# A change to a kernel

A Trainium2 kernel in raw Bass. Each change is traced through the code before it is run; then its result is given, and at the end why.

## The inputs

From the reference program:

~~~python
D_MODEL = 1024
BATCH = 1
SEQ = 2048
DEPTH = 1
CHUNK = 64
MEM_LEN = 256
D_CONV = 3 * D_MODEL // 8
CONV_K = 31
D_POOL = 3 * D_MODEL // 8
POOL_WINDOWS = (2, 4, 8, 16)
N_POOL_GROUPS = len(POOL_WINDOWS)
POOL_GROUP = D_POOL // N_POOL_GROUPS
D_MEM = D_MODEL - D_CONV - D_POOL
N_MEM_HEADS = 4
MEM_HEAD_DIM = D_MEM // N_MEM_HEADS
D_MIX = D_CONV + D_POOL + D_MEM
D_IN = 2 * D_CONV + D_POOL + D_MEM
D_FF = 11 * D_MODEL // 4
FFN_K = 3
LN_EPS = 1e-5
DEEPNORM_ALPHA = (2.0 * DEPTH) ** 0.25
DEEPNORM_BETA = (8.0 * DEPTH) ** -0.25
kernel_name = "hybrid_conv_pool_memxattn_deepnorm_encoder"
_drawn_inputs = setup_inputs
def setup_inputs(seed: int = 0) -> dict:
    key = jax.random.key(seed)
    ks = jax.random.split(key, 24)
    f32 = jnp.float32
    nrm = lambda k, shape, s: jax.random.normal(k, shape, f32) * s
    L = DEPTH
    return {
        "x": nrm(ks[0], (BATCH, SEQ, D_MODEL), 1.0),
        "mem": nrm(ks[1], (BATCH, MEM_LEN, D_MODEL), 1.0),
        "ln0_g": 1.0 + nrm(ks[2], (D_MODEL,), 0.02),
        "ln0_b": nrm(ks[3], (D_MODEL,), 0.02),
        "w_in": nrm(ks[4], (L, D_MODEL, D_IN), D_MODEL ** -0.5),
        "conv_w": nrm(ks[5], (L, CONV_K, D_CONV), CONV_K ** -0.5),
        "conv_b": nrm(ks[6], (L, D_CONV), 0.02),
        "conv_ln_g": 1.0 + nrm(ks[7], (L, D_CONV), 0.02),
        "conv_ln_b": nrm(ks[8], (L, D_CONV), 0.02),
        "pool_w": nrm(ks[9], (L, N_POOL_GROUPS, POOL_GROUP, POOL_GROUP), POOL_GROUP ** -0.5),
        "pool_scale": 1.0 + nrm(ks[10], (L, D_POOL), 0.1),
        "w_mk": nrm(ks[11], (L, D_MODEL, D_MEM), D_MODEL ** -0.5),
        "w_mv": nrm(ks[12], (L, D_MODEL, D_MEM), D_MODEL ** -0.5 * DEEPNORM_BETA),
        "w_out": nrm(ks[13], (L, D_MIX, D_MODEL), D_MIX ** -0.5 * DEEPNORM_BETA),
        "ln1_g": 1.0 + nrm(ks[14], (L, D_MODEL), 0.02),
        "ln1_b": nrm(ks[15], (L, D_MODEL), 0.02),
        "w_up": nrm(ks[16], (L, D_MODEL, 2 * D_FF), D_MODEL ** -0.5),
        "ffn_conv_w": nrm(ks[17], (L, FFN_K, 2 * D_FF), FFN_K ** -0.5),
        "ffn_conv_b": nrm(ks[18], (L, 2 * D_FF), 0.02),
        "w_down": nrm(ks[19], (L, D_FF, D_MODEL), D_FF ** -0.5 * DEEPNORM_BETA),
        "ln2_g": 1.0 + nrm(ks[20], (L, D_MODEL), 0.02),
        "ln2_b": nrm(ks[21], (L, D_MODEL), 0.02),
    }
def setup_inputs(seed=0):
    import zlib
    import numpy as np
    out = dict(_drawn_inputs(seed))
    spreads = {}
    factors = {'mem': 3.846,
     'ln0_g': 2.669,
     'ln0_b': 2.992,
     'conv_b': 7.414,
     'conv_ln_g': 40.429,
     'conv_ln_b': 44.094,
     'w_mk': 4.455,
     'w_mv': 3.731,
     'ln1_g': 2.757,
     'ln1_b': 2.748,
     'ffn_conv_b': 6.926,
     'ln2_g': 8.744,
     'ln2_b': 8.128}
    for name, (base, spread) in spreads.items():
        noise = np.random.default_rng([zlib.crc32(name.encode()), seed]).standard_normal(out[name].shape)
        drawn = base * np.exp(spread * noise) if base else spread * noise
        out[name] = __import__('jax').numpy.asarray(drawn.astype(out[name].dtype))
    for name, factor in factors.items():
        out[name] = (out[name] * factor).astype(out[name].dtype)
    return out
~~~

## The kernel

This version passes the check below. Parts that the changes do not touch are left out, as marked.

~~~python
import concourse.bass as bass
from concourse import mybir
from contextlib import ExitStack
F32 = mybir.dt.float32
F32R = mybir.dt.float32r
ACT = mybir.ActivationFunctionType
ALU = mybir.AluOpType
AX = mybir.AxisListType
P = 128
D = 1024
SEQ = 2048
KT = D // P
# ... lines 13 to 21 left out
D_FF = 11 * D // 4
FFB = D_FF // P
CT = D_CONV // P
QT = D_MEM // P
JT = D_IN // P
ALPHA = 2.0 ** 0.25
# ... lines 28 to 52 left out
def input_phase(nc, a, x0_d, mix_d):
    CH = 512
# ... lines 55 to 61 left out
    with ExitStack() as ctx:
        sb = lambda n, s, d=F32: ctx.enter_context(nc.sbuf_tensor(n, s, d))
        sem = lambda n: ctx.enter_context(nc.semaphore(n))
        w_hi = sb("win_hi", [P, KT, D_IN], F32R)
        w_lo = sb("win_lo", [P, KT, D_IN], F32R)
        xt_hi = sb("x0t_hi", [P, KT, CH], F32R)
        xt_lo = sb("x0t_lo", [P, KT, CH], F32R)
        xs = sb("x_in", [P, 2, D])
# ... lines 70 to 80 left out
        g_b = sb("ln0_gb", [P, 2, D])
        cw = sb("conv_w", [P, CT, CONV_K])
        cb = sb("conv_b", [P, CT])
        ident = sb("ident0", [P, P])
# ... lines 85 to 91 left out
        x_loaded = [sem(f"x_loaded{i}") for i in range(2)]
        raw_loaded = [sem(f"win_loaded{i}") for i in range(2)]
        consts = sem("consts0")
        gb_loaded = sem("gb0_loaded")
# ... lines 96 to 105 left out
        tp_ready = sem("x0t_psum")
# ... lines 107 to 126 left out
        block = ctx.enter_context(nc.Block())
        order = [v for t in range(CT) for v in (t, CT + t)] + list(range(2 * CT, JT))
        def load_x(sp, c, u):
            if not (isinstance(c, int) and c * TT + u < 2):
                sp.wait_ge(x0_norm, c * TT + u - 1)
            sp.dma_start(xs[:, u % 2, :], a["x"][bass.ds(c * CH + u * P, P), :]).then_inc(x_loaded[u % 2], 16)
# ... lines 133 to 135 left out
        def store_mix(sp, c):
            at = c * CH if isinstance(c, int) else sp.snap(c * CH)
# ... lines 138 to 148 left out
        def _(sp):
# ... lines 150 to 157 left out
            for k in range(KT):
                if k >= 2:
                    sp.wait_ge(win_lo, k - 1)
                sp.dma_start(cp[:, k % 2, 0:D_IN], a["w_in"][k * P:(k + 1) * P, :]).then_inc(raw_loaded[k % 2], 16)
# ... lines 162 to 193 left out
        def _(pe):
            def turn(c, n):
                u, b = n // 2, n % 2
                if b == 0:
                    pe.wait_ge(x0_ready, c * TT + u + 1)
                if n >= 2:
                    pe.wait_ge(lo_done, c * 2 * TT + n - 1)
                for i in range(4):
                    k = 4 * b + i
                    last = pe.transpose(tp[:, b, i * P:(i + 1) * P], x0[:, u, k * P:(k + 1) * P], ident[:, :])
                last.then_inc(tp_ready, 1)
# ... lines 205 to 240 left out
        def _(act):
            def norm(c, u):
                act.wait_ge(ln_stats, c * TT + u + 1)
                if not isinstance(c, int):
                    act.wait_ge(x0_stored[u], 16 * c)
                    act.wait_ge(tp_ready, 2 * TT * c)
                act.activation(x0[:, u, :], xs[:, u % 2, :], ACT.Identity, bias=st[:, u, 15:16], scale=st[:, u, 14:15]).then_inc(x0_norm, 1)
            def split_hi(c, n):
                u, b = n // 2, n % 2
                act.wait_ge(tp_ready, 2 * TT * c + n + 1)
                act.activation(xt_hi[:, 4 * b:4 * b + 4, u * P:(u + 1) * P], tp[:, b, :].rearrange("p (k t) -> p k t", k=4), ACT.Copy).then_inc(hi_done, 1)
# ... lines 252 to 268 left out
            def tap_matrix(c, k):
# ... lines 270 to 274 left out
                act.activation(diag[:, k % RING, 1, :], ident[:, :], ACT.Copy, scale=cwt_lo[:, k:k + 1]).then_inc(diag_ready, 1)
            def last_tile_hi(c):
                act.wait_ge(last_gated, c + 1)
                act.wait_ge(halo_hi, c + 1)
                act.activation(glt_hi[:, HALO:HALO + CH], vg[:, 0, DT, 0:CH], ACT.Copy).then_inc(glt_hi_done, 1)
            def last_tile_out(c):
# ... lines 281 to 283 left out
                act.activation(glt_hi[:, 0:HALO], glt_hi[:, CH:CH + HALO].bitcast(F32), ACT.Copy).then_inc(halo_hi, 1)
# ... lines 285 to 288 left out
            for k in range(KT):
                act.wait_ge(raw_loaded[k % 2], 16 * (k // 2 + 1))
                act.activation(w_hi[:, k, :], cp[:, k % 2, 0:D_IN], ACT.Copy).then_inc(win_hi, 1)
            act.wait_ge(consts, 32)
            act.activation(cwt_hi[:, :], cw[:, DT, :], ACT.Copy).then_inc(taps_hi, 1)
# ... lines 294 to 311 left out
        def _(dve):
# ... lines 313 to 317 left out
            def reset():
                dve.sem_clear(chain)
                made[0] = 0
            def stats(c, u):
                dve.wait_ge(x_loaded[u % 2], 16 * (c * (TT // 2) + u // 2 + 1))
# ... lines 323 to 325 left out
            def affine(c, u):
                dve.wait_ge(x0_norm, c * TT + u + 1)
                link(dve.tensor_tensor(x0[:, u, :], x0[:, u, :], g_b[:, 0, :], ALU.mult))
                dve.tensor_tensor(x0[:, u, :], x0[:, u, :], g_b[:, 1, :], ALU.add).then_inc(x0_ready, 1)
# ... lines 330 to 335 left out
            def split_lo(c, n):
                u, b = n // 2, n % 2
                dve.wait_ge(hi_done, 2 * TT * c + n + 1)
                part = (slice(None), slice(4 * b, 4 * b + 4), slice(u * P, (u + 1) * P))
                dve.tensor_tensor(xt_lo[part], tp[:, b, :].rearrange("p (k t) -> p k t", k=4), xt_hi[part].bitcast(F32), ALU.subtract).then_inc(lo_done, 1)
# ... lines 341 to 344 left out
            def last_tile_gate(c):
                dve.wait_ge(evac, c * JT + 2 * CT)
                dve.tensor_tensor(vg[:, 0, DT, 0:CH], vg[:, 0, DT, 0:CH], vg[:, 1, DT, 0:CH], ALU.mult).then_inc(last_gated, 1)
            def last_tile_lo(c):
                dve.wait_ge(glt_hi_done, c + 1)
                dve.tensor_tensor(glt_lo[:, HALO:HALO + CH], vg[:, 0, DT, 0:CH], glt_hi[:, HALO:HALO + CH].bitcast(F32), ALU.subtract).then_inc(glt_lo_done, 1)
            def conv(c):
                done = [0] * DT
                for k in range(CONV_K):
                    if k == GATE_AT:
                        last_tile_gate(c)
                    if k == LOW_AT:
                        last_tile_lo(c)
                    for t in range(DT):
                        src = glu[:, t, k:k + CH]
                        if k == 0:
                            ins = dve.tensor_scalar(conv_of(t), src, cw[:, t, 0:1], cb[:, t:t + 1], ALU.mult, ALU.add)
                        else:
                            dve.wait_ge(chain, done[t])
                            ins = dve.scalar_tensor_tensor(out=conv_of(t), in0=src, scalar=cw[:, t, k:k + 1], in1=conv_of(t), op0=ALU.mult, op1=ALU.add)
                        if k < CONV_K - 1:
                            made[0] += 1
                            done[t] = made[0]
                            ins.then_inc(chain, 1)
                        else:
                            ins.then_inc(conv_done, 1)
            sums = (vg[:, 0, :, :], vg[:, 1, :, :])
            part = lambda x, t0, lo, hi: x[:, t0:CT, lo:hi]
# ... lines 373 to 390 left out
            def pool_end(last):
                link(last)
                link(dve.tensor_copy(rc[:, :, :], rw[:, :, :]))
                dve.tensor_tensor(cp[:, 1, :].rearrange("p (t s) -> p t s", t=CT)[:, :, 0:PH], ptmp[:, :, :], pin[:, :, PH:2 * PH], ALU.subtract).then_inc(pool_done, 1)
# ... lines 395 to 412 left out
            dve.wait_ge(gb_loaded, 32)
# ... lines 414 to 416 left out
            for k in range(KT):
                dve.wait_ge(win_hi, k + 1)
                dve.tensor_tensor(w_lo[:, k, :], cp[:, k % 2, 0:D_IN], w_hi[:, k, :].bitcast(F32), ALU.subtract).then_inc(win_lo, 1)
            dve.wait_ge(taps_hi, 1)
            dve.tensor_tensor(cwt_lo[:, :], cw[:, DT, :], cwt_hi[:, :].bitcast(F32), ALU.subtract).then_inc(taps_lo, 1)
            dve.wait_ge(consts, 32)
# ... lines 423 to 440 left out
def mixing_phase(nc, a, x0_d, mix_d, x1_d):
    CH = 256
# ... lines 443 to 445 left out
    with ExitStack() as ctx:
        sb = lambda n, s, d=F32: ctx.enter_context(nc.sbuf_tensor(n, s, d))
        sem = lambda n: ctx.enter_context(nc.semaphore(n))
# ... lines 449 to 464 left out
        g_b = sb("ln1_gb", [P, 2, D])
# ... lines 466 to 472 left out
        ident = sb("ident1", [P, P])
# ... lines 474 to 481 left out
        consts = sem("consts1")
# ... lines 483 to 497 left out
        x_loaded = [sem(f"x0_loaded{i}") for i in range(2)]
# ... lines 499 to 533 left out
        block = ctx.enter_context(nc.Block())
# ... lines 535 to 556 left out
        def store_x1(sp, c, u):
            sp.wait_ge(x1_ready, c * TT + u + 1)
            sp.dma_start(x1_d[bass.ds(c * CH + u * P, P), :], r1[:, u, :]).then_inc(x1_stored[u], 16)
        def load_x0(sp, c, u):
            if not (isinstance(c, int) and c == 0):
                sp.wait_ge(y_used, 2 * ((c - 1) * TT + u) + 2)
            sp.dma_start(xr[:, u, :], x0_d[bass.ds(c * CH + u * P, P), :]).then_inc(x_loaded[u], 16)
        @block.sync
        def _(sp):
# ... lines 566 to 568 left out
            sp.dma_start(g_b[:, 0, :], a["ln1_g"].rearrange("(o n) -> o n", o=1).to_broadcast((P, D))).then_inc(consts, 16)
            sp.dma_start(g_b[:, 1, :], a["ln1_b"].rearrange("(o n) -> o n", o=1).to_broadcast((P, D))).then_inc(consts, 16)
            sp.dma_start(cln[:, 0, :], a["conv_ln_g"]).then_inc(consts, 16)
            sp.dma_start(cln[:, 1, :], a["conv_ln_b"]).then_inc(consts, 16)
            sp.dma_start(psc[:, :], a["pool_scale"]).then_inc(consts, 16)
# ... lines 574 to 623 left out
        def _(pe):
# ... lines 625 to 638 left out
            def turn(c, u):
                pe.wait_ge(s_norm, c * TT + u + 1)
                for b in range(2):
                    if u > 0:
                        pe.wait_ge(t_lo, 2 * (c * TT + u) + b - 1)
                    for i in range(4):
                        n = 4 * b + i
                        last = pe.transpose(ps_t[:, b, i * P:(i + 1) * P], prob[:, u, n * P:(n + 1) * P], ident[:, :])
                    last.then_inc(t_ready, 1)
# ... lines 648 to 728 left out
        def _(act):
            def query_hi(c, s):
                act.wait_ge(mc_loaded[s], 16 * (c // 2 + 1) if isinstance(c, int) else 8 * (c - s) + 16)
                act.wait_ge(s_ready, c * TT)
                act.activation(q_hi[:, :, :], mc[:, s, 2 * CT:KT, :], ACT.Copy).then_inc(q_h, 1)
            def pooled_hi(c, s):
                if not (isinstance(c, int) and c < 2):
                    act.wait_ge(y_ready, (c - 1) * 2 * TT)
                act.activation(mx_hi[:, s, CT:2 * CT, :], mc[:, s, CT:2 * CT, :], ACT.Copy).then_inc(p_h, 1)
# ... lines 738 to 751 left out
            def swish(c, s):
# ... lines 753 to 757 left out
                act.activation(mx_hi[:, s, 0:CT, :], csq[:, :, :], ACT.Copy).then_inc(c_hi, 1)
            def turned_hi(c, u):
                for b in range(2):
                    act.wait_ge(t_ready, 2 * (c * TT + u) + b + 1)
                    if u == 0 and b == 0:
                        act.wait_ge(o_ready, c)
                    act.activation(pt_hi[:, 4 * b:4 * b + 4, u * P:(u + 1) * P], ps_t[:, b, :].rearrange("p (k t) -> p k t", k=4), ACT.Copy).then_inc(t_hi, 1)
            def attn_hi(c, s):
                act.wait_ge(o_ready, c + 1)
                act.activation(mx_hi[:, s, 2 * CT:KT, :], ps_o[:, :].rearrange("p (t s) -> p t s", t=QT), ACT.Copy).then_inc(o_hi, 1)
            def norm(c, u):
                act.wait_ge(ln_stats, c * TT + u + 1)
                act.activation(r1[:, u, :], r1[:, u, :], ACT.Identity, bias=st[:, u, 15:16], scale=st[:, u, 14:15]).then_inc(ln_norm, 1)
            act.wait_ge(land[0], 16)
            act.activation(memT_hi, r_memT, ACT.Copy).then_inc(prep_hi, 1)
            act.wait_ge(land[1], 16)
            act.activation(wk_hi, r_wk, ACT.Copy).then_inc(prep_hi, 1)
            act.wait_ge(land[2], 16)
            act.activation(wv_hi, r_wv, ACT.Copy).then_inc(prep_hi, 1)
            for k in range(KT):
                act.wait_ge(wo_land[k % 2], 16 * (k // 2 + 1))
                act.activation(wo_hi[:, k, :], r1[:, k % 2, :], ACT.Copy).then_inc(wo_h, 1)
# ... lines 780 to 793 left out
            act.activation(pw_hi, r_pw, ACT.Copy).then_inc(prep_hi, 1)
            for n in range(2 * CT):
# ... lines 796 to 798 left out
                act.activation(wo_hi[:, CT + ci, b * 512:(b + 1) * 512], src, ACT.Copy).then_inc(fold_hi, 1)
# ... lines 800 to 828 left out
        def _(dve):
# ... lines 830 to 834 left out
            def reset():
                dve.sem_clear(chain)
                made[0] = 0
            def query_lo(c, s):
                dve.wait_ge(q_h, c + 1)
                dve.tensor_tensor(q_lo[:, :, :], mc[:, s, 2 * CT:KT, :], q_hi[:, :, :].bitcast(F32), ALU.subtract).then_inc(q_l, 1)
                link(dve.tensor_tensor(csum[:, 0, :], mc[:, s, 0, :], mc[:, s, 1, :], ALU.add))
                dve.tensor_tensor(csum[:, 0, :], csum[:, 0, :], mc[:, s, 2, :], ALU.add).then_inc(c_sum, 1)
            def pooled_lo(c, s):
                dve.wait_ge(p_h, c + 1)
                dve.tensor_tensor(mx_lo[:, s, CT:2 * CT, :], mc[:, s, CT:2 * CT, :], mx_hi[:, s, CT:2 * CT, :].bitcast(F32), ALU.subtract).then_inc(p_l, 1)
            def maxima(c, u):
                dve.wait_ge(s_ready, c * TT + u + 1)
                link(dve.tensor_reduce(sm[:, u, 0:HEADS], ps_s[:, :, :].rearrange("p t (h m) -> p (t h) m", m=MEM), AX.X, ALU.max))
                dve.tensor_scalar(sm[:, u, HEADS:2 * HEADS], sm[:, u, 0:HEADS], -SCALE, None, ALU.mult).then_inc(s_max, 1)
# ... lines 850 to 856 left out
            def deviations(c, s):
                dve.wait_ge(c_mean, c + 1)
                mean = ps_m[:, 0:CH].rearrange("p (o s) -> p o s", o=1).to_broadcast((P, CT, CH))
                dve.tensor_tensor(mc[:, s, 0:CT, :], mc[:, s, 0:CT, :], mean, ALU.subtract).then_inc(c_dev, 1)
            def square_sum(c):
                dve.wait_ge(c_sq, c + 1)
                link(dve.tensor_tensor(csum[:, 1, :], csq[:, 0, :], csq[:, 1, :], ALU.add))
                dve.tensor_tensor(csum[:, 1, :], csum[:, 1, :], csq[:, 2, :], ALU.add).then_inc(c_sum2, 1)
            def scale_conv(c, s):
# ... lines 866 to 868 left out
                dve.tensor_tensor(mc[:, s, 0:CT, :], mc[:, s, 0:CT, :], rstd, ALU.mult).then_inc(c_scl, 1)
            def conv_lo(c, s):
                dve.wait_ge(c_hi, c + 1)
                dve.tensor_tensor(mx_lo[:, s, 0:CT, :], csq[:, :, :], mx_hi[:, s, 0:CT, :].bitcast(F32), ALU.subtract).then_inc(c_lo, 1)
            def turned_lo(c, u):
                for b in range(2):
                    dve.wait_ge(t_hi, 2 * (c * TT + u) + b + 1)
                    part = (slice(None), slice(4 * b, 4 * b + 4), slice(u * P, (u + 1) * P))
                    dve.tensor_tensor(pt_lo[part], ps_t[:, b, :].rearrange("p (k t) -> p k t", k=4), pt_hi[part].bitcast(F32), ALU.subtract).then_inc(t_lo, 1)
            def attn_lo(c, s):
                dve.wait_ge(o_hi, c + 1)
                dve.tensor_tensor(mx_lo[:, s, 2 * CT:KT, :], ps_o[:, :].rearrange("p (t s) -> p t s", t=QT), mx_hi[:, s, 2 * CT:KT, :].bitcast(F32), ALU.subtract).then_inc(o_lo, 1)
            def residual(c, n):
                u, b = n // 2, n % 2
                cols = slice(b * 512, (b + 1) * 512)
                if b == 0:
                    dve.wait_ge(x_loaded[u], 16 * (c + 1))
                    dve.wait_ge(x1_stored[u], 16 * c)
                dve.wait_ge(y_ready, 2 * TT * c + n + 1)
                dve.scalar_tensor_tensor(out=r1[:, u, cols], in0=xr[:, u, cols], scalar=ALPHA, in1=ps_y[:, b, :], op0=ALU.mult, op1=ALU.add).then_inc(y_used, 1)
# ... lines 889 to 893 left out
            def affine(c, u):
                dve.wait_ge(ln_norm, c * TT + u + 1)
                link(dve.tensor_tensor(r1[:, u, :], r1[:, u, :], g_b[:, 0, :], ALU.mult))
                dve.tensor_tensor(r1[:, u, :], r1[:, u, :], g_b[:, 1, :], ALU.add).then_inc(x1_ready, 1)
# ... lines 898 to 901 left out
            for n, (lo, raw, hi) in enumerate(((memT_lo, r_memT, memT_hi), (wk_lo, r_wk, wk_hi), (wv_lo, r_wv, wv_hi))):
                dve.wait_ge(prep_hi, n + 1)
                dve.tensor_tensor(lo, raw, hi.bitcast(F32), ALU.subtract).then_inc(prep_lo, 1)
            for k in range(KT):
                dve.wait_ge(wo_h, k + 1)
                dve.tensor_tensor(wo_lo[:, k, :], r1[:, k % 2, :], wo_hi[:, k, :].bitcast(F32), ALU.subtract).then_inc(wo_l, 1)
            dve.wait_ge(prep_zero, 6)
            for t in range(QT):
                dve.wait_ge(prep_ev, t + 1)
                for h in range(2):
                    r = slice(h * HEAD_DIM, (h + 1) * HEAD_DIM)
                    dve.tensor_tensor(kt_lo[r, t, h, :], ps_s[r, t, 0:MEM], kt_hi[r, t, h, :].bitcast(F32), ALU.subtract).then_inc(kv_lo, 1)
            for t in range(MT):
                dve.wait_ge(prep_ev, QT + t + 1)
                for h in range(2):
# ... lines 917 to 920 left out
                    dve.tensor_tensor(dst, src, hi.bitcast(F32), ALU.subtract).then_inc(kv_lo, 1)
            dve.wait_ge(land[3], 16 * len(pool_blocks))
            dve.wait_ge(consts, 80)
            for t in range(CT):
                last = dve.tensor_scalar(r_pw[:, t, :], r_pw[:, t, :], psc[:, t:t + 1], None, ALU.mult)
            last.then_inc(prep_zero, 1)
            dve.wait_ge(prep_hi, 4)
            dve.tensor_tensor(pw_lo, r_pw, pw_hi.bitcast(F32), ALU.subtract).then_inc(prep_lo, 1)
            for n in range(2 * CT):
# ... lines 930 to 932 left out
                part = (slice(None), CT + ci, slice(b * 512, (b + 1) * 512))
                dve.tensor_tensor(wo_lo[part], src, wo_hi[part].bitcast(F32), ALU.subtract).then_inc(fold_lo, 1)
            def chunk(c, s, before, before2, after=True):
                maxima(c, 0)
                deviations(c, s)
                if before2 is not None:
                    affine(before2, 1)
                normalise(c, 0)
                if before is not None:
                    residual(before, 0)
# ... lines 943 to 947 left out
                if before is not None:
                    residual(before, 1)
                    statistics(before, 0)
                turned_lo(c, 0)
                scale_conv(c, s)
                if before is not None:
                    affine(before, 0)
                    residual(before, 2)
                turned_lo(c, 1)
                conv_lo(c, s)
                pooled_lo(c, s)
                if before is not None:
                    residual(before, 3)
                    statistics(before, 1)
# ... lines 962 to 966 left out
            reset()
            with dve.Fori(1, NCH // 2 - 1) as h:
# ... lines 969 to 971 left out
                reset()
# ... lines 973 to 979 left out
            affine(NCH - 1, 0)
            residual(NCH - 1, 3)
            statistics(NCH - 1, 1)
            affine(NCH - 1, 1)
def ffn_phase(nc, a, x1_d, out):
    HT = SEQ // 2
    NT = HT // P
    NC = HT // 512
    with ExitStack() as ctx:
        sb = lambda n, s, d=F32: ctx.enter_context(nc.sbuf_tensor(n, s, d))
        sem = lambda n: ctx.enter_context(nc.semaphore(n))
# ... lines 991 to 997 stand in the diff
        wv_hi = sb("wvalue_hi", [P, KT, P], F32R)
        wv_lo = sb("wvalue_lo", [P, KT, P], F32R)
        wd_hi = sb("wdown_hi", [P, D], F32R)
        wd_lo = sb("wdown_lo", [P, D], F32R)
        h_hi = sb("hidden_hi", [P, HT], F32R)
        h_lo = sb("hidden_lo", [P, HT], F32R)
        ub_tail = sb("up_tail", [P, 2])
        ub = sb("up_out", [P, 2, 2 + HT])
        cv = sb("up_conv", [P, 2, HT])
        carry = sb("up_carry", [P, 2, FFB, 2])
        fw = sb("ffn_conv_w", [P, 2, FFB, 3])
        fb = sb("ffn_conv_b", [P, 2, FFB])
        g_b = sb("ln2_gb", [P, 2, D])
        ident = sb("ident2", [P, P])
        half = sb("rstd_consts2", [P, 2])
        st = sb("ln2_stats", [P, 2, 16])
        ps_u = ctx.enter_context(nc.psum_tensor("up_ps", [P, 2, HT], F32))
        ps_d = ctx.enter_context(nc.psum_tensor("down_ps", [P, 2, D], F32))
# ... lines 1016 to 1023 stand in the diff
        raw_loaded = [sem(f"ffn_w_loaded{i}") for i in range(3)]
        whi = [sem(f"ffn_w_hi{i}") for i in range(3)]
        wlo = [sem(f"ffn_w_lo{i}") for i in range(3)]
        up_done = sem("up_done")
        evac = [sem("gate_evac"), sem("value_evac")]
        tap0 = [sem("gate_tap0"), sem("value_tap0")]
        conv_done = [sem("gate_conv"), sem("value_conv")]
        tap1 = sem("tap1_done")
        silu_done = sem("silu_done")
        h_mul = sem("hidden_done")
        hhi = sem("hidden_hi_done")
        hlo = sem("hidden_lo_done")
        down_done = sem("down_done")
        down_free = sem("down_free")
# ... lines 1038 to 1043 left out
        out_ready = sem("out_ready")
        out_stored = sem("out_stored")
        zeroed = sem("carry_zeroed")
        chain = sem("dve_chain2")
        block = ctx.enter_context(nc.Block())
        GATE, VALUE, DOWN = 0, 1, 2
        @block.sync
        def _(sp):
            def load_w(s, i, which):
                sp.wait_ge(wlo[which], s)
                if which == DOWN:
                    src = a["w_down"][bass.ds(i * P, P), :]
# ... lines 1056 to 1090 stand in the diff
        @block.gpsimd
        def _(pool):
            build_identity(nc, pool, ident, ident_ok)
            pool.memset(half[:, 0:1], -0.5).then_inc(half_ok, 1)
            pool.memset(half[:, 1:2], EPS).then_inc(half_ok, 1)
            pool.wait_ge(half_ok, 2)
            for first, slots in ((0, (0, 0)), (NT, (0, 1))):
                with pool.Fori(0, NT // 2) as c:
                    step = [pchain, 0]
                    for n, slot in enumerate(slots):
                        pool.wait_ge(ln_var, first + c * 2 + n + 1)
                        rstd_on_pool(pool, st[:, slot, :], half, step).then_inc(ln_stats, 1)
                    pool.sem_clear(pchain)
        @block.tensor
        def _(pe):
            def turn(hf):
# ... lines 1107 to 1119 stand in the diff
                which, b = n // 2, n % 2
                w_hi, w_lo = ((wg_hi, wg_lo), (wv_hi, wv_lo))[which]
                if b == 0:
                    pe.wait_ge(wlo[which], s + 1)
                    pe.wait_ge(evac[which], s)
                tok = slice(b * 512, (b + 1) * 512)
                for k in range(KT):
                    for i, (w, x) in enumerate(exact_parts(w_hi[:, k, :], w_lo[:, k, :], xt_hi[:, k, tok], xt_lo[:, k, tok])):
                        last = pe.matmul(ps_u[:, which, tok], w, x, start=(k == 0 and i == 0), stop=(k == KT - 1 and i == 2))
                last.then_inc(up_done, 1)
            def down(s, t):
                if t == 0:
                    pe.wait_ge(hlo, s + 1)
                    pe.wait_ge(wlo[DOWN], s + 1)
                pe.wait_ge(down_free, NT * s + t + 1)
                tok = slice(t * P, (t + 1) * P)
                for b in range(2):
                    cols = slice(b * 512, (b + 1) * 512)
                    for i, (w, x) in enumerate(exact_parts(h_hi[:, tok], h_lo[:, tok], wd_hi[:, cols], wd_lo[:, cols])):
# ... lines 1139 to 1162 stand in the diff
                act.wait_ge(raw_loaded[which], 16 * (s + 1))
                if which == GATE:
                    act.wait_ge(up_done, 4 * s - 2)
                    dst = wg_hi[:, :, :].rearrange("p k c -> p (k c)")
                elif which == VALUE:
                    act.wait_ge(up_done, 4 * s)
                    dst = wv_hi[:, :, :].rearrange("p k c -> p (k c)")
                else:
                    act.wait_ge(down_done, NT * s)
                    dst = wd_hi[:, :]
                act.activation(dst, raw[:, which, :], ACT.Copy).then_inc(whi[which], 1)
            def evacuate(s, i, which):
                act.wait_ge(up_done, 4 * s + 2 * which + 2)
                act.wait_ge(conv_done[which], s)
                act.wait_ge(hlo, s)
                act.activation(ub[:, which, 2:2 + HT], ps_u[:, which, :], ACT.Copy).then_inc(evac[which], 1)
                past = carry[:, which, bass.ds(i, 1), :].rearrange("p a b -> p (a b)")
                act.activation(ub[:, which, 0:2], past, ACT.Copy).then_inc(own, 1)
                act.wait_ge(own, 1)
                act.activation(ub_tail[:, :], ub[:, which, HT:HT + 2], ACT.Copy).then_inc(own, 1)
                act.wait_ge(own, 2)
                act.activation(past, ub_tail[:, :], ACT.Copy)
                act.activation(cv[:, which, :], ub[:, which, 0:HT], ACT.Identity, scale=fw[:, which, bass.ds(i, 1), 0], bias=fb[:, which, bass.ds(i, 1)]).then_inc(tap0[which], 1)
                act.sem_clear(own)
            def silu(s):
                act.wait_ge(conv_done[GATE], s + 1)
                act.activation(cv[:, GATE, :], cv[:, GATE, :], ACT.Silu).then_inc(silu_done, 1)
            def hidden_hi(s):
# ... lines 1191 to 1202 stand in the diff
                if more:
                    weights_hi(s + 1, GATE)
                if finish is not None:
                    tile = res[:, 0, bass.ds(finish, 1), :].rearrange("p a b -> p (a b)")
# ... lines 1207 to 1236 stand in the diff
        def _(dve):
            made = [0]
            def link(ins):
                made[0] += 1
                ins.then_inc(chain, 1)
                dve.wait_ge(chain, made[0])
            def reset():
                dve.wait_ge(chain, made[0])
                dve.sem_clear(chain)
                made[0] = 0
            def weights_lo(s, which):
                dve.wait_ge(whi[which], s + 1)
                lo, hi = ((wg_lo, wg_hi), (wv_lo, wv_hi), (wd_lo, wd_hi))[which]
                if which == DOWN:
                    lo, hi = lo[:, :], hi[:, :]
                else:
                    lo, hi = lo[:, :, :].rearrange("p k c -> p (k c)"), hi[:, :, :].rearrange("p k c -> p (k c)")
                dve.tensor_tensor(lo, raw[:, which, :], hi.bitcast(F32), ALU.subtract).then_inc(wlo[which], 1)
            def conv(s, i, which):
                dve.wait_ge(tap0[which], s + 1)
                link(dve.scalar_tensor_tensor(out=cv[:, which, :], in0=ub[:, which, 1:1 + HT], scalar=fw[:, which, bass.ds(i, 1), 1],
                                              in1=cv[:, which, :], op0=ALU.mult, op1=ALU.add))
                dve.scalar_tensor_tensor(out=cv[:, which, :], in0=ub[:, which, 2:2 + HT], scalar=fw[:, which, bass.ds(i, 1), 2],
                                         in1=cv[:, which, :], op0=ALU.mult, op1=ALU.add).then_inc(conv_done[which], 1)
            def product(s):
                dve.wait_ge(silu_done, s + 1)
                dve.wait_ge(conv_done[VALUE], s + 1)
                dve.tensor_tensor(cv[:, GATE, :], cv[:, GATE, :], cv[:, VALUE, :], ALU.mult).then_inc(h_mul, 1)
# ... lines 1265 to 1272 stand in the diff
            def statistics(tile, slot):
                dve.bn_stats(st[:, slot, 0:6], tile[:, 0:512])
                link(dve.bn_stats(st[:, slot, 6:12], tile[:, 512:1024]))
                dve.bn_aggr(st[:, slot, 12:14], st[:, slot, 0:12]).then_inc(ln_var, 1)
            def affine(tile, n):
# ... lines 1278 to 1293 stand in the diff
                conv(s, i, GATE)
# ... lines 1295 to 1339 stand in the diff
                statistics(res[:, 1, t, :], t % 2)
                if t > 0:
                    affine(res[:, 1, t - 1, :], NT + t - 1)
            affine(res[:, 1, NT - 1, :], 2 * NT - 1)
def build(nc, a, out):
    x0_d = nc.dram_tensor("x0_scratch", (SEQ, D), F32).ap()
    mix_d = nc.dram_tensor("mix_scratch", (D, SEQ), F32).ap()
    x1_d = nc.dram_tensor("x1_scratch", (SEQ, D), F32).ap()
    input_phase(nc, a, x0_d, mix_d)
    mixing_phase(nc, a, x0_d, mix_d, x1_d)
    ffn_phase(nc, a, x1_d, out)
def kernel(**inputs):
# ... lines 1352 to 1357 left out
    laid = {
# ... lines 1359 to 1370 left out
        "w_up": i["w_up"][0].reshape(KT, P, 2 * FFB, P).transpose(2, 1, 0, 3).reshape(2 * FFB * P, D),
        "ffn_conv_w": by_partition(i["ffn_conv_w"][0].T, 2 * FFB).reshape(P, 2, FFB, 3),
        "ffn_conv_b": by_partition(i["ffn_conv_b"][0], 2 * FFB).reshape(P, 2, FFB),
        "w_down": i["w_down"][0],
        "ln2_g": i["ln2_g"][0], "ln2_b": i["ln2_b"][0],
# ... lines 1376 to 1382 left out
    out = nc.dram_tensor("out_x", (SEQ, D), F32, kind="ExternalOutput").ap()
    build(nc, a, out)
    r = run_bass_kernel_spmd(nc, [arrays], core_ids=[0])
    return r.results[0]["out_x"].reshape(1, SEQ, D)
~~~

## The check

Each version is built for the chip and then run in the instruction-level simulator with its race detector on. The run must end, and the outputs must be finite and agree with the reference within bounds. A version can fail by a data race, a semaphore race, a deadlock, NaN or inf, wrong values, a read of memory that it has not written, or a refusal by the build. The simulator fills memory that was never written with NaN and refuses most reads of bytes that still belong to an earlier tile.

## Change 1, to the kernel above

~~~diff
--- before.py
+++ after.py
@@ -991,7 +991,6 @@
         xt_hi = sb("x1t_hi", [P, KT, HT], F32R)
         xt_lo = sb("x1t_lo", [P, KT, HT], F32R)
         res = sb("residual", [P, 2, NT, D])
-        xs = sb("x1_in", [P, 2, D])
         raw = sb("ffn_w_raw", [P, 3, D])
         wg_hi = sb("wgate_hi", [P, KT, P], F32R)
         wg_lo = sb("wgate_lo", [P, KT, P], F32R)
@@ -1016,8 +1015,8 @@
         consts = sem("consts2")
         gb_loaded = sem("gb2_loaded")
         ident_ok = sem("ident2_ok")
-        x_loaded = [sem(f"x1_loaded{i}") for i in range(2)]
-        x_scaled = sem("x1_scaled")
+        x_loaded = [sem(f"x1_loaded{i}") for i in range(NT)]
+        x_second = sem("x1_second_half")
         tp_ready = sem("x1t_psum")
         xhi = sem("x1t_hi_done")
         xlo = sem("x1t_lo_done")
@@ -1056,35 +1055,38 @@
                 else:
                     src = a["w_up"][bass.ds((which * FFB + i) * P, P), :]
                 sp.dma_start(raw[:, which, :], src).then_inc(raw_loaded[which], 16)
-            sp.dma_start(fw[:, :, :, :], a["ffn_conv_w"]).then_inc(consts, 16)
-            sp.dma_start(fb[:, :, :], a["ffn_conv_b"]).then_inc(consts, 16)
-            for n, v in enumerate((a["ln2_g"], a["ln2_b"])):
-                sp.dma_start(g_b[:, n, :], v.rearrange("(o n) -> o n", o=1).to_broadcast((P, D))).then_inc(gb_loaded, 16)
+            def load_x(hf, t):
+                at = hf * HT + t * P
+                sp.dma_start(res[:, hf, t, :], x1_d[at:at + P, :]).then_inc(x_second if hf else x_loaded[t], 16)
             def store(hf, t):
                 at = hf * HT + t * P
                 sp.wait_ge(out_ready, hf * NT + t + 1)
                 sp.dma_start(out[bass.ds(at, P), :], res[:, hf, bass.ds(t, 1), :].rearrange("p a b -> p (a b)")).then_inc(out_stored, 16)
-            for hf in range(2):
-                s0 = hf * FFB
-                load_w(s0, 0, GATE)
-                load_w(s0, 0, VALUE)
-                for t in range(NT):
-                    sp.wait_ge(x_scaled, hf * NT + max(t - 1, 0))
-                    sp.dma_start(xs[:, t % 2, :], x1_d[hf * HT + t * P:hf * HT + (t + 1) * P, :]).then_inc(x_loaded[t % 2], 16)
-                load_w(s0, 0, DOWN)
-                early = hf * NT
-                first = 1
-                if early:
-                    for which in (GATE, VALUE, DOWN):
-                        load_w(s0 + 1, 1, which)
-                    with sp.Fori(2, early + 2) as i:
-                        for which in (GATE, VALUE, DOWN):
-                            load_w(s0 + i, i, which)
-                        store(hf - 1, i - 2)
-                    first = early + 2
-                with sp.Fori(first, FFB) as i:
-                    for which in (GATE, VALUE, DOWN):
-                        load_w(s0 + i, i, which)
+            for t in range(NT):
+                load_x(0, t)
+                if t == 1:
+                    load_w(0, 0, GATE)
+                if t == 3:
+                    load_w(0, 0, VALUE)
+            sp.dma_start(fw[:, :, :, :], a["ffn_conv_w"]).then_inc(consts, 16)
+            sp.dma_start(fb[:, :, :], a["ffn_conv_b"]).then_inc(consts, 16)
+            load_w(0, 0, DOWN)
+            for n, v in enumerate((a["ln2_g"], a["ln2_b"])):
+                sp.dma_start(g_b[:, n, :], v.rearrange("(o n) -> o n", o=1).to_broadcast((P, D))).then_inc(gb_loaded, 16)
+            for t in range(NT):
+                load_x(1, t)
+            def load_block(s, i):
+                for which in (GATE, VALUE, DOWN):
+                    load_w(s, i, which)
+            with sp.Fori(1, FFB) as i:
+                load_block(i, i)
+            load_block(FFB, 0)
+            load_block(FFB + 1, 1)
+            with sp.Fori(2, NT + 2) as i:
+                load_block(i + FFB, i)
+                store(0, i - 2)
+            with sp.Fori(NT + 2, FFB) as i:
+                load_block(i + FFB, i)
             for t in range(NT):
                 store(1, t)
             sp.wait_ge(out_stored, 16 * 2 * NT)
@@ -1107,13 +1109,16 @@
                 pe.wait_ge(evac[GATE], hf * FFB)
                 pe.wait_ge(evac[VALUE], hf * FFB)
                 for t in range(NT):
-                    pe.wait_ge(x_loaded[t % 2], 16 * (hf * (NT // 2) + t // 2 + 1))
+                    if hf == 0:
+                        pe.wait_ge(x_loaded[t], 16)
+                    elif t == 0:
+                        pe.wait_ge(x_second, 16 * NT)
                     for b in range(2):
                         if t > 1:
                             pe.wait_ge(xlo, 2 * (hf * NT + t) + b - 3)
                         for i in range(4):
                             k = 4 * b + i
-                            last = pe.transpose(ps_u[:, t % 2, b * 512 + i * P:b * 512 + (i + 1) * P], xs[:, t % 2, k * P:(k + 1) * P], ident[:, :])
+                            last = pe.transpose(ps_u[:, t % 2, b * 512 + i * P:b * 512 + (i + 1) * P], res[:, hf, t, k * P:(k + 1) * P], ident[:, :])
                         last.then_inc(tp_ready, 1)
                 pe.wait_ge(xlo, 2 * NT * (hf + 1))
             def up(s, n):
@@ -1139,24 +1144,27 @@
                         last = pe.matmul(ps_d[:, t % 2, cols], w, x, start=(i == 0), stop=(i == 2))
                 last.then_inc(down_done, 1)
             pe.wait_ge(ident_ok, 2)
-            for hf in range(2):
-                turn(hf)
-                for n in range(4):
-                    up(hf * FFB, n)
-                with pe.Fori(1, FFB) as i:
-                    s = i + hf * FFB
-                    for n in (0, 1):
-                        up(s, n)
-                    for t in (0, 1, 2):
-                        down(s - 1, t)
-                    up(s, 2)
-                    for t in (3, 4):
-                        down(s - 1, t)
-                    up(s, 3)
-                    for t in (5, 6, 7):
-                        down(s - 1, t)
-                for t in range(NT):
-                    down(hf * FFB + FFB - 1, t)
+            def block(s):
+                for n in (0, 1):
+                    up(s, n)
+                for t in (0, 1, 2):
+                    down(s - 1, t)
+                up(s, 2)
+                for t in (3, 4):
+                    down(s - 1, t)
+                up(s, 3)
+                for t in (5, 6, 7):
+                    down(s - 1, t)
+            turn(0)
+            for n in range(4):
+                up(0, n)
+            with pe.Fori(1, FFB) as s:
+                block(s)
+            turn(1)
+            with pe.Fori(FFB, 2 * FFB) as s:
+                block(s)
+            for t in range(NT):
+                down(2 * FFB - 1, t)
         @block.scalar
         def _(act):
             def weights_hi(s, which):
@@ -1191,12 +1199,15 @@
                 act.wait_ge(h_mul, s + 1)
                 act.wait_ge(down_done, NT * s)
                 act.activation(h_hi[:, :], cv[:, GATE, :], ACT.Copy).then_inc(hhi, 1)
-            act.wait_ge(consts, 32)
-            act.wait_ge(zeroed, 1)
             def normalise(hf, t, slot, n):
                 act.wait_ge(ln_stats, n + 1)
                 act.activation(res[:, hf, t, :], res[:, hf, t, :], ACT.Identity, bias=st[:, slot, 15:16], scale=st[:, slot, 14:15]).then_inc(ln_norm, 1)
-            def block(s, i, more=True, finish=None):
+            def turned_hi(hf, t):
+                for b in range(2):
+                    act.wait_ge(tp_ready, 2 * (hf * NT + t) + b + 1)
+                    act.activation(xt_hi[:, 4 * b:4 * b + 4, t * P:(t + 1) * P],
+                                   ps_u[:, t % 2, b * 512:(b + 1) * 512].rearrange("p (k t) -> p k t", k=4), ACT.Copy).then_inc(xhi, 1)
+            def block(s, i, more=True, finish=None, turning=False):
                 evacuate(s, i, GATE)
                 if finish is not None:
                     act.wait_ge(ln_stats, finish + 1)
@@ -1207,30 +1218,31 @@
                     act.activation(tile, tile, ACT.Identity, bias=st[:, 0, 15:16], scale=st[:, 0, 14:15]).then_inc(ln_norm, 1)
                 silu(s)
                 evacuate(s, i, VALUE)
+                if turning:
+                    for t in range(NT):
+                        turned_hi(1, t)
                 if more:
                     weights_hi(s + 1, VALUE)
                 weights_hi(s, DOWN)
                 hidden_hi(s)
-            for hf in range(2):
-                s0 = hf * FFB
-                act.wait_ge(raw_loaded[GATE], 16 * (s0 + 1))
-                act.wait_ge(up_done, 4 * s0)
-                act.activation(wg_hi[:, :, :].rearrange("p k c -> p (k c)"), raw[:, GATE, :], ACT.Copy).then_inc(whi[GATE], 1)
-                weights_hi(s0, VALUE)
-                for t in range(NT):
-                    for b in range(2):
-                        act.wait_ge(tp_ready, 2 * (hf * NT + t) + b + 1)
-                        act.activation(xt_hi[:, 4 * b:4 * b + 4, t * P:(t + 1) * P],
-                                       ps_u[:, t % 2, b * 512:(b + 1) * 512].rearrange("p (k t) -> p k t", k=4), ACT.Copy).then_inc(xhi, 1)
-                    act.activation(res[:, hf, t, :], xs[:, t % 2, :], ACT.Copy, scale=ALPHA).then_inc(x_scaled, 1)
-                block(s0, 0)
-                early = hf * NT
-                if early:
-                    with act.Fori(1, early + 1) as i:
-                        block(i + s0, i, finish=i - 1)
-                with act.Fori(early + 1, FFB - 1) as i:
-                    block(i + s0, i)
-                block(s0 + FFB - 1, FFB - 1, more=False)
+            for t in range(NT):
+                turned_hi(0, t)
+                if t == 3:
+                    act.wait_ge(raw_loaded[GATE], 16)
+                    act.activation(wg_hi[:, :, :].rearrange("p k c -> p (k c)"), raw[:, GATE, :], ACT.Copy).then_inc(whi[GATE], 1)
+            weights_hi(0, VALUE)
+            act.wait_ge(consts, 32)
+            act.wait_ge(zeroed, 1)
+            block(0, 0)
+            with act.Fori(1, FFB - 1) as i:
+                block(i, i)
+            block(FFB - 1, FFB - 1, turning=True)
+            block(FFB, 0)
+            with act.Fori(1, NT + 1) as i:
+                block(i + FFB, i, finish=i - 1)
+            with act.Fori(NT + 1, FFB - 1) as i:
+                block(i + FFB, i)
+            block(2 * FFB - 1, FFB - 1, more=False)
             for t in range(NT):
                 normalise(1, t, t % 2, NT + t)
         @block.vector
@@ -1265,8 +1277,12 @@
             def hidden_lo(s):
                 dve.wait_ge(hhi, s + 1)
                 dve.tensor_tensor(h_lo[:, :], cv[:, GATE, :], h_hi[:, :].bitcast(F32), ALU.subtract).then_inc(hlo, 1)
-            def add(hf, s, t):
+            def add(hf, s, t, first=False):
                 dve.wait_ge(down_done, NT * s + t + 1)
+                if first:
+                    dve.scalar_tensor_tensor(out=res[:, hf, t, :], in0=res[:, hf, t, :], scalar=ALPHA, in1=ps_d[:, t % 2, :],
+                                             op0=ALU.mult, op1=ALU.add).then_inc(down_free, 1)
+                    return
                 dve.tensor_tensor(res[:, hf, t, :], res[:, hf, t, :], ps_d[:, t % 2, :], ALU.add).then_inc(down_free, 1)
             dve.memset(carry[:, :, :, :], 0.0).then_inc(zeroed, 1)
             dve.memset(st[:, 0, 0:2], 0.0).then_inc(down_free, 2)
@@ -1278,16 +1294,14 @@
                 dve.wait_ge(ln_norm, n + 1)
                 link(dve.tensor_tensor(tile, tile, g_b[:, 0, :], ALU.mult))
                 dve.tensor_tensor(tile, tile, g_b[:, 1, :], ALU.add).then_inc(out_ready, 1)
-            def finish_before(s, i):
-                conv(s - 1, i - 1, VALUE)
+            def block(hf, s, i, before=None, more=True, finish=None, first=False):
+                conv(s - 1, i - 1 if before is None else before, VALUE)
                 product(s - 1)
                 weights_lo(s, VALUE)
                 weights_lo(s - 1, DOWN)
                 hidden_lo(s - 1)
-            def block(hf, s, i, more=True, finish=None):
-                finish_before(s, i)
                 for t in (0, 1, 2):
-                    add(hf, s - 1, t)
+                    add(hf, s - 1, t, first)
                 if finish is not None:
                     tile = res[:, 0, bass.ds(finish, 1), :].rearrange("p a b -> p (a b)")
                     statistics(tile, 0)
@@ -1295,45 +1309,48 @@
                 if more:
                     weights_lo(s + 1, GATE)
                 for t in (3, 4):
-                    add(hf, s - 1, t)
+                    add(hf, s - 1, t, first)
                 if finish is not None:
                     affine(tile, finish)
                 for t in (5, 6, 7):
-                    add(hf, s - 1, t)
-            for hf in range(2):
-                s0 = hf * FFB
-                weights_lo(s0, GATE)
-                weights_lo(s0, VALUE)
-                for t in range(NT):
-                    for b in range(2):
-                        dve.wait_ge(xhi, 2 * (hf * NT + t) + b + 1)
-                        part = (slice(None), slice(4 * b, 4 * b + 4), slice(t * P, (t + 1) * P))
-                        dve.tensor_tensor(xt_lo[part], ps_u[:, t % 2, b * 512:(b + 1) * 512].rearrange("p (k t) -> p k t", k=4),
-                                          xt_hi[part].bitcast(F32), ALU.subtract).then_inc(xlo, 1)
-                dve.wait_ge(x_scaled, NT * (hf + 1))
-                conv(s0, 0, GATE)
-                weights_lo(s0 + 1, GATE)
+                    add(hf, s - 1, t, first)
+            def turned_lo(hf, t):
+                for b in range(2):
+                    dve.wait_ge(xhi, 2 * (hf * NT + t) + b + 1)
+                    part = (slice(None), slice(4 * b, 4 * b + 4), slice(t * P, (t + 1) * P))
+                    dve.tensor_tensor(xt_lo[part], ps_u[:, t % 2, b * 512:(b + 1) * 512].rearrange("p (k t) -> p k t", k=4),
+                                      xt_hi[part].bitcast(F32), ALU.subtract).then_inc(xlo, 1)
+            for t in range(NT):
+                turned_lo(0, t)
+                if t == 3:
+                    weights_lo(0, GATE)
+            weights_lo(0, VALUE)
+            conv(0, 0, GATE)
+            weights_lo(1, GATE)
+            block(0, 1, 1, first=True)
+            reset()
+            with dve.Fori(2, FFB) as i:
+                block(0, i, i)
                 reset()
-                early = hf * NT
-                if early:
-                    dve.wait_ge(down_free, NT * FFB + 2)
-                    dve.wait_ge(gb_loaded, 32)
-                    with dve.Fori(1, early + 1) as i:
-                        block(hf, i + s0, i, finish=i - 1)
-                        reset()
-                with dve.Fori(early + 1, FFB - 1) as i:
-                    block(hf, i + s0, i)
-                    reset()
-                s = s0 + FFB - 1
-                block(hf, s, FFB - 1, more=False)
-                conv(s, FFB - 1, VALUE)
-                product(s)
-                weights_lo(s, DOWN)
-                hidden_lo(s)
-                if hf == 0:
-                    for t in range(NT):
-                        add(hf, s, t)
-                    reset()
+            for t in range(NT):
+                turned_lo(1, t)
+            block(0, FFB, 0, before=FFB - 1)
+            dve.wait_ge(down_free, NT * FFB + 2)
+            dve.wait_ge(gb_loaded, 32)
+            block(1, FFB + 1, 1, finish=0, first=True)
+            reset()
+            with dve.Fori(2, NT + 1) as i:
+                block(1, i + FFB, i, finish=i - 1)
+                reset()
+            with dve.Fori(NT + 1, FFB - 1) as i:
+                block(1, i + FFB, i)
+                reset()
+            s = 2 * FFB - 1
+            block(1, s, FFB - 1, more=False)
+            conv(s, FFB - 1, VALUE)
+            product(s)
+            weights_lo(s, DOWN)
+            hidden_lo(s)
             for t in range(NT):
                 add(1, s, t)
                 dve.wait_ge(down_free, NT * s + t + 3)
~~~

### Trace

1. The hunks in order, with NT = 8, FFB = 22, HT = 1024.
   - SBUF: `xs` (8 KiB a partition) goes.
   - Semaphores: `x_loaded` grows from 2 to 8, `x_scaled` goes, `x_second` arrives.
   - Sync: x1 is loaded straight into `res`, both halves up front; the weight and store loops become one sequence, s = 0..43.
   - `turn`: new waits; transposes read `res` instead of `xs`.
   - Tensor loop: `down` of block 21 moves into block 22, after `turn(1)`.
   - Scalar: `turned_hi`; the ALPHA copy goes; block 21 gets `turning=True`.
   - Vector `add`: `first` applies ALPHA in a `scalar_tensor_tensor` reading `ps_d`.
   - Vector `block`: `before` and `first`; `turned_lo`; the half boundary is merged.

2. Removed names. `x_scaled` had one increment (the ACT copy) and two waits (sync load, vector before `conv`). All three are deleted, as are both reads of `xs`. No printed line of `ffn_phase` still names either. SBUF only shrinks, and six more semaphores are small beside the 256 on the core, of which some are reserved.

3. Do the loads land before the transposes? Tile t of half 0 has its own `x_loaded[t]`, one DMA each, and PE waits for 16. The eight half-1 DMAs share `x_second`, and the only wait is `16 * NT` = 128, the full total. The Trainium skill's DMA page warns that an intermediate count on a shared semaphore says nothing about which bytes landed; 128 is not intermediate. This closes.

4. Are x1 bytes in DRAM when the block begins? The old code also loaded x1 tiles with no cross-phase wait inside this block. Sixteen loads now start early rather than two, so the end of the mixing phase must cover its last stores. Those sync lines (574 to 623) are left out, so nothing is concluded against the change from them.

5. First half start. SP issues tiles 0, 1, GATE weights, 2, 3, VALUE weights and the rest; `wlo >= 0` never blocks. PE at t = 2, b = 0 waits `xlo >= 1`, which is tile 0's bank 0 split. ACT after tile 3 waits `raw_loaded[GATE] >= 16`, already issued. DVE after tile 3 waits `whi[GATE] >= 1`, which ACT gives right there. PE at t = 4, b = 0 needs `xlo >= 5`, given before either detour. No cycle. `up(0,0)` then needs `xlo` 16 and `wlo[0]` 1.

6. Could the first add overwrite `res` before PE has read it? `add(0, 0, t, first=True)` waits `down_done >= t + 1`. That increment sits on a matmul issued after all of `turn(0)`, and matmuls complete in program order by the skill's TensorE page. The DMA is also ordered: x_loaded to PE to `down_done` to DVE. For half 1, `add(1, 22, t, first=True)` waits 177 + t, after `turn(1)` took `x_second`. Both WAR and RAW close.

7. Is ALPHA applied exactly once? Half 0: `block(0, 1, 1, first=True)` passes `first` to all eight tiles; i = 2..21 and s = 22 are plain. Half 1: only s = 23 has it, adding down(22). So each tile ends as ALPHA·x + 22 products. Transposes see unscaled x in both halves, since nothing writes `res[:, 1]` before s = 23. Operand legality: one PSUM input, fp32, output in SBUF.

8. Successive adds on one tile: PE's down(s+1, t) needs `down_free >= 8(s+1) + t + 1`. With the initial 2, that means 8(s+1) + t − 1 adds done, which covers add (s, t), number 8s + t + 1. RAW on `res` is ordered through PE.

9. The boundary, suspected of deadlock. DVE block 21 does weights_lo(21, VALUE), DOWN 20, hidden_lo(20), adds of 20, conv GATE 21, and weights_lo(22, GATE). The last needs `whi[GATE] >= 23`: ACT block 21 runs weights_hi(22, GATE) before `silu`, needing `up_done >= 86` and the 23rd GATE load. SP reaches that load after DOWN 21, which needs `wlo[DOWN] >= 21`, set earlier in DVE block 21. Fine.

10. ACT block 21 evacuates VALUE (`up_done >= 88`) and then enters `turned_hi(1, t)`. PE finishes down(20, 5..7), which needs only DVE adds, and enters `turn(1)` with evac counts 22 and 22. Its t = 2 waits `xlo >= 17`, the first half-1 split. DVE goes to `turned_lo(1)` directly after block 21. All three engines meet without a cycle. After this ACT does weights_hi(22, VALUE), DOWN 21, then hidden_hi(21), which needs `h_mul >= 22`. DVE gives it in `block(0, 22, 0, before=21)` from conv VALUE 21 and product 21, neither waiting on those later ACT steps.

11. Can turning overwrite live data? `xt_hi` is rewritten after `up_done >= 88`, when all ups of s = 21 have finished; `xt_lo` after `xhi`, hence later still. `ps_u` is rewritten only after both evacuations. A bank is reused only after its `xlo`, which follows both the ACT and DVE reads, so no bank collision. `up(22, 0)` waits for `xlo` 32 through the end of `turn`.

12. PE block 22: down(21, 0) needs `hlo >= 22` and `wlo[DOWN] >= 22`, both given by DVE before `add(0, 21, 0)`. up(22, 2) needs `wlo[VALUE] >= 23`, given before the adds too. conv GATE 22 needs `tap0[GATE] >= 23`; ACT's evacuate waits `up_done >= 90`, `conv_done` 22 and `hlo` 22, all available. `before=FFB - 1` picks VALUE taps 21 for s = 21, while evacuate(22, 0) reads carry 0, last written at s = 0. The indices are right.

13. Finishing. `wait_ge(down_free, 178)` equals 2 + 176 adds, so half 0 is complete. Finishes: vector 0 at s = 23, then 1..7 for i = 2..8; scalar i = 1..8 gives 0..7. SP loads s = 24 and then store(0, 0) needs `out_ready >= 1`, produced in DVE block 23; loading DOWN 24 needs `wlo[DOWN] >= 24`, set early in DVE block 24, before anything needing the loads behind that store. At i = 9, store(0, 7) needs 8, produced at s = 30, while SP has loaded through 31. It closes.

14. Chain counter: `reset()` precedes every loop and ends every body. Blocks 22 and 23 share one count statically, and the reset waits for `made[0]` before clearing. Trip totals: loads 0, 1..21, 22, 23, 24..31, 32..43; ACT 0, 1..20, 21, 22, 23..30, 31..42, 43; DVE 1, 2..21, 22, 23, 24..30, 31..42, 43. All match, and the final `s` is 43.

15. Constants: `consts` and `zeroed` are waited for on ACT before `block(0, 0)`, the first use of `fw`, `fb` and `carry`; DVE's conv follows through `tap0`. `gb_loaded` 32 is waited for before the first `affine`.

16. Weighing: no fault found. The riskiest new access is the in-place first add over `res`, which PE transposes and DMA fills. It is closed by `dve.wait_ge(down_done, NT * s + t + 1)` behind PE's waits in `turn`. The residual doubt is the unseen end of the mixing phase. The forecast is that it passes.

Verdict before the run: it passes the check (chance of passing: 88 in 100).

### Result

The version passed the check.

## Why change 1 passed

A near version failed with a semaphore race:

~~~text
SemaphoreRace: SP (I-4526) increments semaphore 204:x1_loaded0 from 16 to 32 and is not ordered after PE (I-4730)'s wait for it >= 16, which can be met by SP (I-4508) (incremented it to 16) and also by this update: on hardware the wait may pass after either.
~~~

From that version to this one:

~~~diff
--- before.py
+++ after.py
@@ -1017,4 +1017,5 @@
         ident_ok = sem("ident2_ok")
         x_loaded = [sem(f"x1_loaded{i}") for i in range(NT)]
+        x_second = sem("x1_second_half")
         tp_ready = sem("x1t_psum")
         xhi = sem("x1t_hi_done")
@@ -1057,5 +1058,5 @@
             def load_x(hf, t):
                 at = hf * HT + t * P
-                sp.dma_start(res[:, hf, t, :], x1_d[at:at + P, :]).then_inc(x_loaded[t], 16)
+                sp.dma_start(res[:, hf, t, :], x1_d[at:at + P, :]).then_inc(x_second if hf else x_loaded[t], 16)
             def store(hf, t):
                 at = hf * HT + t * P
@@ -1109,5 +1110,8 @@
                 pe.wait_ge(evac[VALUE], hf * FFB)
                 for t in range(NT):
-                    pe.wait_ge(x_loaded[t], 16 * (hf + 1))
+                    if hf == 0:
+                        pe.wait_ge(x_loaded[t], 16)
+                    elif t == 0:
+                        pe.wait_ge(x_second, 16 * NT)
                     for b in range(2):
                         if t > 1:
~~~

The change issues all half-1 loads up front, with nothing on SP waiting for PE to finish with half 0's tiles. Any semaphore shared between the halves would then be raised again while PE might still be waiting on its first value.

The near version did that: `load_x` ended in `.then_inc(x_loaded[t], 16)` for both halves, and PE waited `16 * (hf + 1)`. The message names the pair: SP I-4526 takes `x1_loaded0` from 16 to 32 and is not ordered after PE I-4730's wait for 16, nor after SP I-4508's increment to 16, which that wait counts, so two updates could meet that wait. The deciding rule is the message's.

In this version, `x_second if hf else x_loaded[t]` sends half 1 elsewhere. Each `x_loaded[t]` gets one increment of 16 and one wait for 16. `x_second` gets eight increments and one wait for `16 * NT` = 128, which only all eight can meet. That agrees with the Trainium skill's DMA page: an intermediate count of a shared semaphore does not say which bytes landed; here the wait takes the full total.

In the kernel before the change the two `x_loaded` semaphores were reused, but `sp.wait_ge(x_scaled, ...)` preceded each load. Its increment came from ACT after that slot's earlier turn, which held the next load behind PE's wait.

On a chip. No chip run of this version is shown, and a pass in the simulator leaves that open.

The trace in hindsight. Step 3 decided it: one increment per `x_loaded[t]`, and the full 128 on `x_second`.

Step 8 holds: the wait `NT * s + t + 1` with argument s+1, less the initial 2, leaves 8s + t + 7 adds. That is the step's figure 8(s+1) + t − 1, and it covers add (s, t), number 8s + t + 1.

Step 13 holds: half-0 tile 7 gets its affine in the DVE trip i = 8, s = 30, and `store(0, i - 2)` for tile 7 is in SP's trip i = 9, after the loads of block 31.

Step 4 rested on left-out lines; the pass settles it for the simulator.

To carry over. When loads are hoisted so that no wait separates two uses of one DMA semaphore, check that each wait value can be met by one set of increments only: a separate semaphore per use, or one wait for the full total.
